# A change to a kernel

A Trainium2 kernel in raw Bass. Each change is traced through the code before it is run; then its result is given, and at the end why.

## The inputs

From the reference program:

~~~python
D_MODEL = 1024
BATCH = 1
SEQ = 1024
DEPTH = 2
GRID_W = 64
CTX_LEN = 256
HEAD_DIM = 64
EPS = 1e-6
NEG_INF = -1e30
A_HEADS = 8
A_KV_HEADS = 2
A_GROUP = A_HEADS // A_KV_HEADS
A_WINDOW = 128
A_BLOCK = 128
A_WIDTH = A_HEADS * HEAD_DIM
A_KV_WIDTH = A_KV_HEADS * HEAD_DIM
ROPE_BASE = 10000.0
B_GROUPS = 4
B_WIDTH = B_GROUPS * HEAD_DIM
CONV_W = 3
R_HEADS = 4
R_WIDTH = R_HEADS * HEAD_DIM
R_CHUNK = 128
F_GROUPS = 4
F_WIDTH = F_GROUPS * HEAD_DIM
N_BRANCH = 4
IN_NAMES = ("a_q", "a_k", "a_v", "a_z", "b_u", "b_b", "b_c", "b_z", "r_q", "r_k", "r_v", "r_z", "f_u", "f_z", "merge")
IN_SIZES = (A_WIDTH, A_KV_WIDTH, A_KV_WIDTH, A_WIDTH, B_WIDTH, B_WIDTH, B_WIDTH, B_WIDTH,
            R_WIDTH, R_WIDTH, R_WIDTH, R_WIDTH, F_WIDTH, F_WIDTH, N_BRANCH * D_MODEL)
IN_WIDTH = sum(IN_SIZES)
CTX_KV_NAMES = ("a_k", "a_v", "r_k", "r_v")
kernel_name = "hybrid_gated_branch_diffusion_trunk"
_drawn_inputs = setup_inputs
def setup_inputs(seed: int = 0) -> dict:
    key = jax.random.key(seed)
    ks = jax.random.split(key, 18)
    f32 = jnp.float32
    def nrm(k, shape, scale):
        return jax.random.normal(k, shape, f32) * scale
    decay_base = jnp.log(2.0 ** (5.0 + jnp.arange(R_HEADS, dtype=f32)) - 1.0)
    return {
        "x": nrm(ks[0], (BATCH, SEQ, D_MODEL), 1.0),
        "c": nrm(ks[1], (BATCH, D_MODEL), 1.0),
        "ctx": nrm(ks[2], (BATCH, CTX_LEN, D_MODEL), 1.0),
        "c_ctx": nrm(ks[3], (D_MODEL,), 1.0),
        "w_ada": nrm(ks[4], (DEPTH, D_MODEL, 3 * D_MODEL), 0.5 * D_MODEL ** -0.5),
        "b_ada": nrm(ks[5], (DEPTH, 3 * D_MODEL), 0.02),
        "norm_pre": 1.0 + nrm(ks[6], (DEPTH, D_MODEL), 0.05),
        "norm_post": 1.0 + nrm(ks[7], (DEPTH, D_MODEL), 0.05),
        "w_in": nrm(ks[8], (DEPTH, D_MODEL, IN_WIDTH), D_MODEL ** -0.5),
        "attn_sink": nrm(ks[9], (DEPTH, A_HEADS), 0.5),
        "conv_w": nrm(ks[10], (DEPTH, CONV_W, B_WIDTH), CONV_W ** -0.5),
        "conv_b": nrm(ks[11], (DEPTH, B_WIDTH), 0.02),
        "ret_decay": decay_base + nrm(ks[12], (DEPTH, 2, R_HEADS), 0.1),
        "w_o_attn": nrm(ks[13], (DEPTH, A_WIDTH, D_MODEL), A_WIDTH ** -0.5),
        "w_o_conv": nrm(ks[14], (DEPTH, B_WIDTH, D_MODEL), B_WIDTH ** -0.5),
        "w_o_ret": nrm(ks[15], (DEPTH, R_WIDTH, D_MODEL), R_WIDTH ** -0.5),
        "w_o_fourier": nrm(ks[16], (DEPTH, F_WIDTH, D_MODEL), F_WIDTH ** -0.5),
        "w_out": nrm(ks[17], (DEPTH, D_MODEL, D_MODEL), D_MODEL ** -0.5),
    }
def setup_inputs(seed=0):
    import zlib
    import numpy as np
    out = dict(_drawn_inputs(seed))
    spreads = {}
    factors = {'norm_post': 2.73, 'attn_sink': 8.0, 'conv_b': 8.0}
    for name, (base, spread) in spreads.items():
        noise = np.random.default_rng([zlib.crc32(name.encode()), seed]).standard_normal(out[name].shape)
        drawn = base * np.exp(spread * noise) if base else spread * noise
        out[name] = __import__('jax').numpy.asarray(drawn.astype(out[name].dtype))
    for name, factor in factors.items():
        out[name] = (out[name] * factor).astype(out[name].dtype)
    return out
~~~

## The kernel

This version passes the check below. Parts that the changes do not touch are left out, as marked.

~~~python
from contextlib import ExitStack
import concourse.bass as bass
from concourse import mybir
import numpy as np
F32 = mybir.dt.float32
F32R = mybir.dt.float32r
BF16 = mybir.dt.bfloat16
ALU = mybir.AluOpType
ACT = mybir.ActivationFunctionType
AX = mybir.AxisListType
P = 128
D = 1024
KT = D // P
SEQ = 1024
# ... lines 15 to 17 left out
HD = 64
# ... lines 19 to 21 left out
RH = 4
SCALE = HD ** -0.5
UNIT = 512
RING = 4
# ... lines 26 to 28 left out
A_Q, A_K, A_V, A_Z, B_U, B_B, B_C, B_Z, R_Q, R_K, R_V, R_Z, F_U, F_Z, MERGE = (
    0, 4, 5, 6, 10, 12, 14, 16, 18, 20, 22, 24, 26, 28, 30)
Z_A, Z_B, Z_R, Z_F, ZT = 0, 4, 6, 8, 10
FILL = (R_Z, R_Z + 1, F_Z, F_Z + 1)
# ... lines 33 to 35 left out
        self.layer, self.ctx, self.full = layer, ctx, full
        self.s = 1 if ctx else 0
        self.T = CTX if ctx else SEQ
        self.BW = min(512, self.T)
        self.NB = self.T // self.BW
        self.NT = self.T // P
# ... lines 42 to 46 left out
        self.done = 0 if ctx else 1 if layer else self.NB
class Count:
    def __init__(self, eng):
        self.eng, self.n, self.i, self.per = eng, {}, None, {}
    def now(self, name, more=0):
        v = self.n.get(name, 0) + more
        if self.i is not None and self.per.get(name):
            return self.i * self.per[name] + v
        return v
    def take(self, name, by=1):
        self.n[name] = self.n.get(name, 0) + by
        return self.now(name)
    def up(self, name, by=1):
        self.n[name] = self.n.get(name, 0) + by
        return by
    def skip(self, name, by):
        self.n[name] = self.n.get(name, 0) + by
    def loop(self, times, body, **per):
        before = dict(self.n)
# ... lines 66 to 73 left out
def tables():
    out = {}
    n = np.arange(SEQ)
    half = HD // 2
    inv = (10000.0 ** (-np.arange(0, half, 2, dtype=np.float64) / half)).astype(np.float32)
    pos = np.stack([n // GRID_W, n % GRID_W]).astype(np.float32)
    p = np.arange(P) % HD
    axis, r = p // 32, p % 32
    ang = (pos[axis] * inv[r % 16][:, None]).astype(np.float64)
    sign = np.where(r < 16, -1.0, 1.0)[:, None]
    out["rope"] = np.stack([np.cos(ang), sign * np.sin(ang)], 1).astype(np.float32)
    k = np.arange(CTX)
    a = 2 * np.pi * (np.outer(k, k) % CTX) / CTX
# ... lines 87 to 93 stand in the diff
    for s, size in enumerate((SEQ, CTX)):
        norm = (size * HD) ** -0.5
        for g in range(2):
            bd[s, g * HD:(g + 1) * HD, 0, g * HD:(g + 1) * HD] = np.cos(a) * norm
            bd[s, g * HD:(g + 1) * HD, 1, g * HD:(g + 1) * HD] = -np.sin(a) * norm
    out["dft_head"] = bd.astype(np.float32)
    i, j = np.arange(P)[:, None], np.arange(P)[None, :]
    out["mask"] = np.stack([np.where(j >= i, 0, NEG), np.where(j <= i, 0, NEG)], 1).astype(np.float32)
    out["ident"] = np.eye(P, dtype=np.float32)
    xidx = np.where(i < HD, j + 1, P - j)
    out["ret"] = np.stack([np.maximum(j - i, 0), SCALE * (j >= i), np.maximum(i - j, 0), SCALE * (i >= j), xidx], 1).astype(np.float32)
    sel = np.zeros((P, 2), np.float32)
# ... lines 106 to 110 left out
def trunk(nc, a, out):
    with ExitStack() as ctx:
        def at(name, shape, offset, dt=F32):
            words = int(np.prod(shape[1:])) * (1 if dt != BF16 else 0.5)
            assert SBUF_START + 4 * (offset + words) <= 229368, name
            return nc.alloc_sbuf_tensor_at(name, shape, dt, offset=SBUF_START + 4 * offset)
# ... lines 117 to 119 left out
        RAW = Z + 2 * ZT * 512
        raw = at("w_raw", [P, RING, UNIT], RAW)
        w_hi = at("w_hi", [P, RING, UNIT], RAW + 2048, F32R)
        w_lo = at("w_lo", [P, RING, UNIT], RAW + 4096, F32R)
        W = RAW + 6144
# ... lines 125 to 215 left out
        r_stat = at("r_stat", [P, 4, 8 * RH], W + 12352)
        r_e = at("r_exp", [P, RH, 2, P], W + 16384)
        r_tab = at("r_table", [P, 5, P], W + 17408)
# ... lines 219 to 224 stand in the diff
        y_post = at("y_post", [P, KT, 512], W)
        x_post = at("x_post", [P, KT, 512], W + 4096)
        y_first = at("y_post_first", [P, KT, SEQ], 0)
        x_post_first = at("x_post_first", [P, KT, SEQ], 8192)
# ... lines 229 to 233 left out
        ps = ctx.enter_context(nc.psum_tensor("ps", [P, 8, 512], F32))
        x_mid = nc.dram_tensor("x_mid", (SEQ, D), F32, kind="Internal").ap()
# ... lines 236 to 255 left out
        sem = {n: ctx.enter_context(nc.semaphore(n)) for n in names}
        landed = [ctx.enter_context(nc.semaphore(f"w_landed{r}")) for r in range(RING)]
        x_in = [ctx.enter_context(nc.semaphore(f"x_in{t}")) for t in range(SEQ // P)]
# ... lines 259 to 274 left out
        units, tile_no, raw_no, turned_no = 0, {}, {}, {}
        for n, p in enumerate(passes):
            p.tiles = [*range(R_Z), *FILL, F_U, F_U + 1] if p.full else [A_K, A_V, R_K, R_K + 1, R_V, R_V + 1]
            for t in p.tiles:
                tile_no[n, t] = len(tile_no)
                if t < A_Z or B_C <= t < B_Z or R_Q <= t < R_Z:
                    raw_no[n, t] = len(raw_no)
                if t in (A_V, R_V, R_V + 1):
# ... lines 283 to 292 stand in the diff
        total_units = units
        def feeds_next(p, b):
            return not p.ctx and p.layer + 1 < DEPTH and b == 0
# ... lines 296 to 345 left out
        def _(eng):
# ... lines 347 to 362 left out
            def cols(w, k0, col, kk=4):
                return w[k0 * P:(k0 + kk) * P, bass.ds(eng.snap(col), P)].rearrange("(k p) n -> p k n", p=P)
            k4 = {"k": 4, "n": P}
            def tiles(l, first, count):
                w = a["w_in"][l]
                def body(i):
                    for t in range(2):
                        for u in range(2):
                            load(cols(w, 4 * u, i * (2 * P) + (first + t) * P), k4)
# ... lines 372 to 379 left out
            def fourier(p):
                if p.ctx:
                    for n in range(2):
# ... lines 383 to 389 stand in the diff
                l = p.layer
                wo = ((a["w_o_attn"][l], 0), (a["w_o_rest"][l], 0), (a["w_o_rest"][l], 2), (a["w_o_rest"][l], 2))
                def body(i, start=0, more=False):
                    for j in range(4):
                        for u in range(2):
                            load(cols(a["w_in"][l], 4 * u, i * P + (start + MERGE + 8 * j) * P), k4)
                        w, k0 = wo[j]
                        load(cols(w, k0, i * P + start * P), k4)
# ... lines 398 to 423 left out
        def _(eng):
            tally = Count(eng)
            eng.sem_inc(sem["w_split"], tally.up("w_split", RING))
            def low(r):
                eng.wait_ge(sem["w_high"], tally.take("w_high"))
                eng.tensor_tensor(w_lo[:, r, :], raw[:, r, :], w_hi[:, r, :].bitcast(F32),
                                  ALU.subtract).then_inc(sem["w_split"], tally.up("w_split"))
# ... lines 431 to 477 left out
            def norm(p):
# ... lines 479 to 481 left out
                for b in range(p.done, p.NB):
                    for k in range(0, KT, 2):
                        eng.wait_ge(sem["hT_high"], tally.take("hT_high"))
                        c = slice(p.h0 + b * p.BW, p.h0 + (b + 1) * p.BW)
                        eng.tensor_tensor(hT[1][:, k, c], n_tmp[:, k % 4, 0:p.BW], hT[0][:, k, c].bitcast(F32),
                                          ALU.subtract).then_inc(sem["hT_low"], tally.up("hT_low"))
                        tally.skip("hT_high", 1)
            first = 0
# ... lines 490 to 501 left out
        def _(eng):
            tally = Count(eng)
            eng.sem_inc(sem["w_used"], tally.up("w_used", RING))
# ... lines 505 to 507 left out
            def mm(dst, lhsT, rhs, start, stop):
                return eng.matmul(dst, lhsT, rhs, start=start, stop=stop)
            def slot():
                eng.wait_ge(sem["w_split"], tally.take("w_split"))
                unit[0] += 1
                return (unit[0] - 1) % RING
            def three(dst, a_hi, a_lo, b_hi, b_lo, start, stop):
                mm(dst, a_hi, b_hi, start, False)
                mm(dst, a_hi, b_lo, False, False)
                return mm(dst, a_lo, b_hi, False, stop)
            def modulation(l):
                eng.wait_ge(sem["silu_c"], tally.take("silu_c"))
                for k in range(KT):
                    eng.wait_ge(ada_in[k], 16)
                    for n in range(6):
                        ins = mm(ps[0:2, n, :], sT[:, :, k], w_ada[:, k, n * 512:(n + 1) * 512], k == 0, k == KT - 1)
# ... lines 524 to 558 left out
                            last.then_inc(sem["w_used"], tally.up("w_used"))
# ... lines 560 to 581 left out
                                    last.then_inc(sem["w_used"], tally.up("w_used"))
# ... lines 583 to 715 left out
            def retention(p, fill):
                order = outside_in(p)[::-1]
                def scores(i):
                    c = slice(order[i] * P, (order[i] + 1) * P)
                    for h in range(RH):
                        rows = slice(h % 2 * HD, h % 2 * HD + HD)
# ... lines 722 to 747 left out
                            last.then_inc(sem["ret_yT"], tally.up("ret_yT"))
                project(p, 2, between=turn_outputs)
            def fourier(p):
# ... lines 751 to 778 stand in the diff
                    eng.wait_ge(sem["y_out"], tally.now("y_out", 1 - p.TB))
                def body(i, first=False, more=False, turn=False):
                    for j, (tile, count) in enumerate(BRANCH):
                        eng.wait_ge(sem["gate"], tally.take("gate"))
                        for u in range(2):
                            r = slot()
                            for k in range(4):
                                kk, w = 4 * u + k, slice(k * P, (k + 1) * P)
                                last = three(ps[:, j % 2, 0:p.BW], w_hi[:, r, w], w_lo[:, r, w],
                                             hT[0][:, kk, at_], hT[1][:, kk, at_], kk == 0, kk == KT - 1)
                            last.then_inc(sem["w_used"], tally.up("w_used"))
# ... lines 790 to 804 left out
                        last.then_inc(sem["w_used"], tally.up("w_used"))
                        for k in range(2 * j, 2 * j + 2) if more else ():
                            r = slot()
                            mm(ps[0:4, 4, :], s4[:, k, :], w_hi[:, r, :], k == 0, False)
                            mm(ps[0:4, 4, :], s4[:, k, :], w_lo[:, r, :], False, k == KT - 1).then_inc(
                                sem["w_used"], tally.up("w_used"))
# ... lines 811 to 830 left out
                for half in range(2):
# ... lines 832 to 839 left out
                    for k in range(KT):
# ... lines 841 to 864 left out
                        last.then_inc(sem["w_used"], tally.up("w_used"))
# ... lines 866 to 924 left out
        def _(eng):
# ... lines 926 to 934 left out
            def act(dst, src, func=ACT.Copy, **kw):
                return eng.activation(dst, src, func, **kw)
            def split_high(count):
                for _ in range(count):
                    if split[0] >= total_units:
                        return
                    r = split[0] % RING
                    split[0] += 1
                    eng.wait_ge(landed[r], tally.take(f"w_landed{r}", 16))
                    eng.wait_ge(sem["w_used"], tally.take("w_used"))
                    act(w_hi[:, r, :], raw[:, r, :]).then_inc(sem["w_high"], tally.up("w_high"))
# ... lines 946 to 1015 left out
            def evacuate(p, t, dst, func=ACT.Copy, **kw):
# ... lines 1017 to 1024 left out
                eng.wait_ge(sem["w_used"], tally.take("w_used__done", 2))
                first = 6 + tile_no[p.n, t] % 2 if p.late else fill_bank(p, t) if t in FILL else 2 * (tile_no[p.n, t] % 2)
                act(dst, banks(first, p), func, **kw).then_inc(sem["proj_out"], tally.up("proj_out"))
            def queries_high(p, t):
# ... lines 1029 to 1033 left out
                for hh in range(2):
                    rows = slice(hh * HD, hh * HD + HD)
# ... lines 1036 to 1126 left out
            def states(p):
                if p.full:
                    tile_range(p, FILL[0], FILL[0] + 1)
                into, first = ret_store(p)[3], 6 if p.late else 2
                for i, n in enumerate(outside_in(p)):
                    eng.wait_ge(sem["inc"], tally.take("inc"))
                    act(into[:, n, :, :], ps[:, first + i % 2, 0:RH * HD].rearrange("p (h d) -> p h d", h=RH)).then_inc(sem["inc_saved"], tally.up("inc_saved"))
# ... lines 1134 to 1137 left out
            def retention(p):
                order = outside_in(p)[::-1]
                eng.dma_start(f_bd[:, :], a["dft_head"][p.s].rearrange("p c n -> p (c n)")).then_inc(sem["head_in"], tally.up("head_in", 16))
# ... lines 1141 to 1148 left out
                for i, n in enumerate(order):
                    eng.wait_ge(sem["ret_y"], tally.take("ret_y"))
                    for h in range(RH):
                        ins = act(r_y[:, n, h, :], ps[:, 2 + i % 2, h * HD:(h + 1) * HD],
                                  accum_out=r_stat[:, 0, n * RH + h:n * RH + h + 1])
                        ins.then_inc(sem["ret_y_saved"], tally.up("ret_y_saved")) if h == RH - 1 else ins.then_inc(
# ... lines 1155 to 1157 left out
                for i in range(p.NT - 2, p.NT):
                    squares(i)
                tile_range(p, FILL[3], FILL[3] + 1)
                eng.wait_ge(sem["ret_var"], tally.take("ret_var"))
# ... lines 1162 to 1172 stand in the diff
                    act(yT[1][0][:, tile:tile + count, 0:p.BW], src).then_inc(sem["y_hi"], tally.up("y_hi"))
            def sources(p, b):
                src = (a["ctx"][0] if p.ctx else a["x"][0]) if p.layer == 0 else (c_mid if p.ctx else x_mid)
                dst = (out[0] if p.layer == DEPTH - 1 else x_mid) if not p.ctx else c_mid
                rows = slice(b * p.BW, (b + 1) * p.BW)
                return [m[rows, :].rearrange("(t p) n -> p t n", p=P) for m in (src, dst)]
# ... lines 1179 to 1185 left out
            def merge(p, b):
# ... lines 1187 to 1190 left out
                if latent:
                    behind, part = (latent, 1) if p.opens else (passes[p.n + 1], 0)
# ... lines 1193 to 1201 left out
                def body(i, first=False, more=False):
                    for j in range(4):
# ... lines 1204 to 1208 left out
                        eng.wait_ge(sem["w_used"], tally.take("w_used__done", 2))
                        eng.wait_ge(sem["opart_free"], tally.take("opart_free"))
                        act(tmp[:, j % 2, 0:p.BW], ps[:, j % 2, 0:p.BW], ACT.Sigmoid).then_inc(sem["gate"], tally.up("gate"))
# ... lines 1212 to 1225 left out
                    if more:
                        eng.wait_ge(sem["w_used"], tally.now("w_used__done"))
                        act(n_row[0:4, :], ps[0:4, 4, :]).then_inc(sem["ada_row"], tally.up("ada_row"))
                def loop(times, more):
                    units = 20 if more else 12
# ... lines 1231 to 1243 left out
                def out_squares(half):
                    eng.wait_ge(sem["w_used"], tally.take("w_used__done", 8))
# ... lines 1246 to 1251 left out
                if on:
                    eng.wait_ge(sem["w_used"], tally.now("w_used__done"))
# ... lines 1254 to 1343 left out
        def _(eng):
# ... lines 1345 to 1347 left out
            eng.sem_inc(sem["four_done"], tally.up("four_done", 2))
# ... lines 1349 to 1354 left out
            def tt(dst, x, y, op=ALU.mult):
                return eng.tensor_tensor(dst, x, y, op)
            def constants():
                eng.wait_ge(sem["const_in"], tally.take("const_in", 48))
                eng.tensor_copy(ident_r[:, :], ident[:, :]).then_inc(sem["dve_own"], tally.up("dve_own"))
                eng.tensor_copy(mask_r[:, :, :], m_mask[:, :, :]).then_inc(sem["dve_own"], tally.up("dve_own"))
                eng.wait_ge(sem["dve_own"], tally.now("dve_own"))
# ... lines 1362 to 1365 left out
                eng.tensor_scalar(lt[:, 1, :], decay[:, :], -1.0, None, ALU.mult).then_inc(sem["dve_own"], tally.up("dve_own"))
                eng.wait_ge(sem["dve_own"], tally.now("dve_own"))
# ... lines 1368 to 1371 left out
                    eng.tensor_scalar(zeta[:, :, :], zeta[:, :, :], SCALE, None, ALU.mult).then_inc(sem["dve_own"], tally.up("dve_own"))
# ... lines 1373 to 1379 left out
                eng.tensor_scalar(lt[:, 4, :], lt[:, 2, :], -1.0, None, ALU.add).then_inc(sem["dve_own"], tally.up("dve_own"))
                eng.wait_ge(sem["dve_own"], tally.now("dve_own"))
                tt(lt[:, 4, :], lt[:, 1, :], lt[:, 4, :], ALU.subtract).then_inc(sem["dve_own"], tally.up("dve_own"))
                eng.wait_ge(sem["dve_own"], tally.now("dve_own"))
                eng.reciprocal(lt[:, 5, :], lt[:, 2, :]).then_inc(sem["dve_own"], tally.up("dve_own"))
                eng.wait_ge(sem["dve_own"], tally.now("dve_own"))
                tt(lt[:, 4, :], lt[:, 4, :], lt[:, 5, :]).then_inc(sem["dve_own"], tally.up("dve_own"))
                eng.wait_ge(sem["dve_own"], tally.now("dve_own"))
            def log_gamma_last():
                eng.wait_ge(sem["log_ln"], tally.take("log_ln"))
                tt(lt[:, 4, :], lt[:, 4, :], lt[:, 3, :], ALU.add).then_inc(sem["dve_own"], tally.up("dve_own"))
                eng.wait_ge(sem["dve_own"], tally.now("dve_own"))
                eng.tensor_scalar(lt[:, 5, :], decay[:, :], 0.0, None, ALU.min).then_inc(sem["dve_own"], tally.up("dve_own"))
                eng.wait_ge(sem["dve_own"], tally.now("dve_own"))
                tt(lg[:, :], lt[:, 5, :], lt[:, 4, :], ALU.subtract).then_inc(sem["dve_own"], tally.up("dve_own"))
                eng.wait_ge(sem["dve_own"], tally.now("dve_own"))
                eng.tensor_copy(lgd[0:HD, :], lg[0:HD, 0:RH]).then_inc(sem["dve_own"], tally.up("dve_own"))
                eng.wait_ge(sem["dve_own"], tally.now("dve_own"))
                eng.tensor_copy(lgd[HD:P, :], lg[HD:P, RH:2 * RH]).then_inc(sem["log_gamma"], tally.up("log_gamma"))
            def next_modulation():
                cols = n_cols[:, :, :, :].rearrange("p n c r -> p (n c) r")
                for s in range(2):
                    tt(n_sum[:, s, :], cols[:, :, s], cols[:, :, 2 + s], ALU.add).then_inc(sem["dve_own"], tally.up("dve_own"))
                eng.wait_ge(sem["dve_own"], tally.now("dve_own"))
                for s in range(2):
                    tt(n_sum[:, s, :], n_sum[:, s, :], n_bias[:, :], ALU.add).then_inc(sem["dve_own"], tally.up("dve_own"))
                eng.wait_ge(sem["dve_own"], tally.now("dve_own"))
                for s in range(2):
                    ins = tt(n_gate[:, s, :], n_sum[:, s, 2 * KT:3 * KT], n_post[:, :])
                    ins.then_inc(sem["gate_cols"], tally.up("gate_cols")) if s else ins.then_inc(sem["dve_own"], tally.up("dve_own"))
                for s in range(2):
                    eng.tensor_copy(mod[:, s, 1, :], n_sum[:, s, 0:KT]).then_inc(sem["dve_own"], tally.up("dve_own"))
                    eng.scalar_tensor_tensor(mod[:, s, 0, :], n_sum[:, s, KT:2 * KT], 1.0, gpre[:, :],
                                                  ALU.add, ALU.mult).then_inc(sem["dve_own"], tally.up("dve_own"))
            def modulation(p):
                eng.wait_ge(sem["silu_c"], tally.take("silu_c"))
                for s in range(2):
                    eng.tensor_copy(s4[:, :, s], sT[:, s, :]).then_inc(sem["dve_own"], tally.up("dve_own"))
                eng.wait_ge(sem["dve_own"], tally.now("dve_own"))
                for s in range(2):
                    tt(s4[:, :, 2 + s], sT[:, s, :], s4[:, :, s].bitcast(F32), ALU.subtract).then_inc(sem["dve_own"], tally.up("dve_own"))
# ... lines 1421 to 1431 left out
                cols = ps[:, 6, 0:4 * KT].rearrange("p (k s) -> p k s", s=2)
                for s in range(2):
                    eng.tensor_copy(mod[:, s, 1, :], cols[:, 0:KT, s]).then_inc(sem["dve_own"], tally.up("dve_own"))
                    eng.scalar_tensor_tensor(mod[:, s, 0, :], cols[:, KT:2 * KT, s], 1.0, gpre[:, :],
                                                  ALU.add, ALU.mult).then_inc(sem["dve_own"], tally.up("dve_own"))
                eng.wait_ge(sem["dve_own"], tally.now("dve_own"))
# ... lines 1438 to 1444 left out
                eng.reciprocal(n_stat[:, 0, at_], n_stat[:, 2, at_]).then_inc(sem["dve_own"], tally.up("dve_own"))
                eng.wait_ge(sem["dve_own"], tally.now("dve_own"))
# ... lines 1447 to 1461 left out
            def low_part(p, b, k):
                c = slice(p.h0 + b * p.BW, p.h0 + (b + 1) * p.BW)
                eng.wait_ge(sem["hT_high"], tally.take("hT_high"))
                ins = tt(hT[1][:, k, c], n_tmp[:, k % 4, 0:p.BW], hT[0][:, k, c].bitcast(F32), ALU.subtract)
# ... lines 1466 to 1490 left out
            def to(p, t, outs, last=True):
# ... lines 1492 to 1495 left out
                    eng.stream_shuffle(turned[:, 0:p.T], src[:, 0:p.T], [(i + 16) % 32 for i in range(32)]).then_inc(sem["dve_own"], tally.up("dve_own"))
                    eng.wait_ge(sem["dve_own"], tally.now("dve_own"))
                    table = rope_a if t <= A_K else rope
                    tt(src[:, 0:p.T], src[:, 0:p.T], table[:, 0, :]).then_inc(sem["dve_own"], tally.up("dve_own"))
                    tt(turned[:, 0:p.T], turned[:, 0:p.T], table[:, 1, :]).then_inc(sem["dve_own"], tally.up("dve_own"))
                    eng.wait_ge(sem["dve_own"], tally.now("dve_own"))
                for n, (dst, row, rows) in enumerate(outs):
                    x = src[row:row + rows, 0:p.T]
                    ins = eng.tensor_copy(dst, x) if p.ctx else tt(dst, x, turned[row:row + rows, 0:p.T], ALU.add)
                    ins.then_inc(sem["raw_free"], tally.up("raw_free")) if last and n == len(outs) - 1 else ins.then_inc(sem["dve_own"], tally.up("dve_own"))
            def split_queries(p, t):
# ... lines 1507 to 1511 left out
                for hh in range(2):
                    rows, other = slice(hh * HD, hh * HD + HD), slice(HD - hh * HD, P - hh * HD)
                    for dst, n0, n in queries(2 * t + hh, p.T):
                        ins = tt(dst[other, :], src[rows, n0:n0 + n], dst[rows, :].bitcast(F32), ALU.subtract)
# ... lines 1516 to 1526 left out
            def a_keys(p):
# ... lines 1528 to 1534 left out
                for which in range(2):
                    outs = halves(kx[:, 0, which, :], kx[:, 1, which, :])
                    for n, (dst, row, rows) in enumerate(outs):
                        src = key[row:row + rows, :]
                        if which == 0:
                            ins = eng.tensor_copy(dst, src)
                        else:
                            high = kx[row:row + rows, row // HD, 0, :]
                            ins = tt(dst, src, high.bitcast(F32), ALU.subtract)
# ... lines 1544 to 1565 left out
            def attention(p):
# ... lines 1567 to 1582 left out
                def low(g, c):
                    blocks = chunk(p, steps[2 * g][0], c)
                    if blocks:
# ... lines 1586 to 1589 left out
                        tt(pT_lo[:, 2 * c:2 * c + blocks, heads_of(g), :], turned_chunk(c, blocks), high, ALU.subtract).then_inc(
                            sem[f"pT_low{c}"], tally.up(f"pT_low{c}"))
                def add_halves(g):
# ... lines 1593 to 1595 left out
                    for half in range(2):
                        rows = slice(half * HD, half * HD + HD)
                        ins = tt(o_sum[rows, g % 2, :, :], ps[0:HD, 7, :].rearrange("p (h n) -> p h n", h=4)[:, half::2, :],
                                 o_low[:, half::2, :], ALU.add)
                        ins.then_inc(sem["out_sum"], tally.up("out_sum")) if half else ins.then_inc(
# ... lines 1601 to 1623 left out
            def convolution(p):
                for j in range(2):
# ... lines 1626 to 1633 left out
                    eng.tensor_scalar(y, u[:, 1:1 + p.T], convw[:, j, 0:1], convw[:, j, 3:4], ALU.mult, ALU.add).then_inc(sem["dve_own"], tally.up("dve_own"))
                    eng.wait_ge(sem["dve_own"], tally.now("dve_own"))
                    eng.scalar_tensor_tensor(y, u[:, 2:2 + p.T], convw[:, j, 1:2], y, ALU.mult, ALU.add).then_inc(sem["dve_own"], tally.up("dve_own"))
                    eng.wait_ge(sem["dve_own"], tally.now("dve_own"))
                    eng.scalar_tensor_tensor(y, u[:, 3:3 + p.T], convw[:, j, 2:3], y, ALU.mult, ALU.add).then_inc(sem["dve_own"], tally.up("dve_own"))
# ... lines 1639 to 1645 left out
            def decay_tables():
                eng.wait_ge(sem["ret_exp"], tally.take("ret_exp", RH))
                for d in range(2):
                    side = r_tab[:, 1 + 2 * d, :].unsqueeze(1).to_broadcast([P, RH, P])
                    tt(r_e[:, :, d, :], r_e[:, :, d, :], side).then_inc(sem["dve_own"], tally.up("dve_own"))
                eng.wait_ge(sem["dve_own"], tally.now("dve_own"))
                tt(dt_[:, :, :], r_e[:, :, 0, :], r_e[:, :, 1, :], ALU.add).then_inc(sem["dve_own"], tally.up("dve_own"))
            def scan(p, d, s):
                rows = slice(d * HD, (d + 1) * HD)
# ... lines 1655 to 1657 left out
                for h in range(RH):
                    eng.scalar_tensor_tensor(new[:, h, :], r_prev[rows, order[s], h, :], gch[rows, h:h + 1],
                                             r_inc[rows, order[s], h, :], ALU.mult, ALU.add).then_inc(
                                                 sem["dve_own"], tally.up("dve_own"))
            def states(p):
                r_prev, r_kz = ret_store(p)[2], ret_store(p)[4]
                for d in range(2):
                    rows = slice(d * HD, (d + 1) * HD)
                    dst = r_prev[rows, d * (p.NT - 1), :, :]
                    (eng.memset(dst, 0.0) if p.ctx else eng.tensor_copy(dst, state_c[rows, :, :])).then_inc(sem["dve_own"], tally.up("dve_own"))
# ... lines 1668 to 1671 left out
                for i in range(p.NT):
                    eng.wait_ge(sem["k_turned"], tally.take("k_turned"))
                    k = ps[:, i % 2 + (4 if p.late else 0), 0:RH * HD].rearrange("p (h d) -> p h d", h=RH)
                    for d in range(2):
                        ins = tt(r_kz[:, i % 2, :, d, :], k, zeta[:, d, :].unsqueeze(2).to_broadcast([P, RH, HD]))
                        ins.then_inc(sem["kz"], tally.up("kz")) if d else ins.then_inc(sem["dve_own"], tally.up("dve_own"))
# ... lines 1678 to 1681 left out
            def last_states(p, i):
                s = p.NT // 2 + i
                if s < (p.NT if p.ctx else p.NT - 1):
# ... lines 1685 to 1687 left out
            def retention(p):
                order = outside_in(p)[::-1]
                def center(i):
                    n = order[i]
                    m = slice(n * RH, (n + 1) * RH)
                    eng.wait_ge(sem["ret_y_saved"], tally.take("ret_y_saved"))
                    eng.tensor_scalar(r_stat[:, 0, m], r_stat[:, 0, m], 1.0 / HD, None, ALU.mult).then_inc(sem["dve_own"], tally.up("dve_own"))
                    eng.wait_ge(sem["dve_own"], tally.now("dve_own"))
                    tt(r_y[:, n, :, :], r_y[:, n, :, :], r_stat[:, 0, m].unsqueeze(2).to_broadcast([P, RH, HD]),
                       ALU.subtract).then_inc(sem["ret_mean"], tally.up("ret_mean"))
                for i, n in enumerate(order):
                    eng.wait_ge(sem["sT"], tally.take("sT"))
                    if i > 1:
                        eng.wait_ge(sem["ret_y"], tally.take("ret_y"))
                    for h in range(2):
                        ins = tt(r_sc[:, i % 2, h::2, :],
                                 ps[:, h, 0:2 * P].rearrange("p (j n) -> p j n", j=2), dt_[:, h::2, :])
                        ins.then_inc(sem["sc"], tally.up("sc")) if h else ins.then_inc(sem["dve_own"], tally.up("dve_own"))
# ... lines 1706 to 1709 left out
                for i in range(p.NT - 2, p.NT):
# ... lines 1711 to 1714 left out
                eng.tensor_scalar(r_stat[:, 1, 0:m], r_stat[:, 3, 0:m], 1.0 / HD, EPS, ALU.mult, ALU.add).then_inc(sem["ret_var"], tally.up("ret_var"))
# ... lines 1716 to 1719 left out
                for b in range(p.NB):
                    g, c = slice(b * p.TB * RH, (b + 1) * p.TB * RH), slice(b * p.TB, (b + 1) * p.TB)
                    y = r_y[:, c, :, :].rearrange("p c h d -> p (c h) d")
                    tt(y, y, r_stat[:, 0, g].unsqueeze(2).to_broadcast([P, p.TB * RH, HD])).then_inc(sem["ret_norm"], tally.up("ret_norm"))
                def fold(j):
                    if not p.ctx:
# ... lines 1726 to 1732 stand in the diff
                    for j in range(2):
                        eng.wait_ge(sem["ret_yT"], tally.take("ret_yT"))
                        zz = z_pass[p.s][:, b, Z_R + j, :]
# ... lines 1736 to 1744 stand in the diff
                for part in range(1 if p.ctx else 2):
                    for j in range(2):
                        places = z_tile(p, Z_F + j)[:, :, 0, :]
                        if not p.ctx:
                            places = places[:, :, part::2]
# ... lines 1750 to 1756 stand in the diff
                    tt(yT[1][1][:, tile:tile + count, 0:p.BW], z_pass[p.s][:, b, tile:tile + count, :],
                            yT[1][0][:, tile:tile + count, 0:p.BW].bitcast(F32), ALU.subtract).then_inc(sem["y_split"], tally.up("y_split"))
            def merge(p, b):
                tmp = tmp_blk[b]
                eng.wait_ge(sem["y_split"], tally.now("y_split"))
                acc = tmp[:, 2, 0:p.BW]
                ada, latent = feeds_next(p, b), normed_early(p, b)
                if latent:
                    behind, part = (latent, 1) if p.opens else (passes[p.n + 1], 0)
                def early_norm(i, j):
                    if i == 1 and j == 3:
                        mean(latent, 0)
                    if i == 2 and j == 3:
                        one_over_root(latent, 0)
                        if latent.layer:
                            eng.wait_ge(sem["x_out"], 16 * (passes[0].NT + p.TB))
# ... lines 1773 to 1779 left out
                def body(i, more=False):
                    at_ = slice(i, i + 1) if ada or latent else bass.ds(i, 1)
                    for j in range(4):
# ... lines 1783 to 1787 left out
                        eng.wait_ge(sem["w_used"], tally.take("w_used__done", 3))
# ... lines 1789 to 1792 left out
                        else:
# ... lines 1794 to 1796 left out
                            tt(acc, acc, t, ALU.add).then_inc(sem["dve_own"], tally.up("dve_own"))
# ... lines 1798 to 1806 left out
                    eng.tensor_copy(tot[0][:, at_, 0:p.BW], acc.unsqueeze(1)).then_inc(sem["dve_own"], tally.up("dve_own"))
                    eng.wait_ge(sem["dve_own"], tally.now("dve_own"))
                    tt(tot[1][:, at_, 0:p.BW], acc.unsqueeze(1),
                            tot[0][:, at_, 0:p.BW].bitcast(F32), ALU.subtract).then_inc(sem["tot_done"], tally.up("tot_done"))
# ... lines 1811 to 1831 left out
                for half in range(2):
                    eng.wait_ge(sem["w_used"], tally.take("w_used__done", KT))
# ... lines 1834 to 1837 left out
                tt(stat[:, 1, 4:4 + p.TB], stat[:, 0, 0:p.TB], stat[:, 0, 4:4 + p.TB], ALU.add).then_inc(sem["dve_own"], tally.up("dve_own"))
                eng.wait_ge(sem["dve_own"], tally.now("dve_own"))
                eng.tensor_scalar(stat[:, 1, 0:p.TB], stat[:, 1, 4:4 + p.TB], 1.0 / D, EPS, ALU.mult, ALU.add).then_inc(sem["out_mean"], tally.up("out_mean"))
# ... lines 1841 to 1845 left out
                for t in range(p.TB):
                    at_ = slice(2 * t, 2 * t + 2)
                    eng.scalar_tensor_tensor(new_tokens(p, b)[:, at_, :], y[:, at_, :], stat[:, 1, t:t + 1], x[:, at_, :], ALU.mult, ALU.add).then_inc(sem["x_new"], tally.up("x_new"))
# ... lines 1849 to 1916 left out
~~~

## The check

Each version is built for the chip and then run in the instruction-level simulator with its race detector on. The run must end, and the outputs must be finite and agree with the reference within bounds. A version can fail by a data race, a semaphore race, a deadlock, NaN or inf, wrong values, a read of memory that it has not written, or a refusal by the build. The simulator fills memory that was never written with NaN and refuses most reads of bytes that still belong to an earlier tile.

## Change 1, to the kernel above

~~~diff
--- before.py
+++ after.py
@@ -87,7 +87,9 @@
     out["dft_c"] = np.stack([np.cos(a), np.sin(a)]).astype(np.float32)
     n, m = np.arange(SEQ // 2), np.arange(SEQ // 2)
     a = np.stack([2 * np.pi * (np.outer(n, 2 * m + odd) % SEQ) / SEQ for odd in range(2)])
-    out["dft_x"] = np.stack([np.cos(a), np.sin(a)], 1).astype(np.float32)
+    a = np.stack([np.cos(a), np.sin(a)], 1)[:, :, 0:SEQ // 4]
+    a[:, 1, 0] = 1 - 2 * (m % 2)
+    out["dft_x"] = a.astype(np.float32)
     k = np.arange(HD)
     a = 2 * np.pi * (np.outer(k, k) % HD) / HD
     bd = np.zeros((2, P, 2, P), np.float64)
@@ -219,6 +221,7 @@
         f_u = at("f_uT", [P, 2, SEQ], W)
         f_ab = [at("f_ab_hi", [P, 8, 2, 2, P], W + 2048, F32R), at("f_ab_lo", [P, 8, 2, 2, P], W + 6144, F32R)]
         f_fold = at("f_fold", [P, 2, 2, 512], W + 10240)
+        f_sides = at("f_sides", [P, 2, 2, 2, 256], W + 4096)
         f_bd = at("f_head", [P, 2 * P], W + 12544)
         yT = {1: [at("yT_hi", [P, ZT, 512], W, F32R), at("yT_lo", [P, ZT, 512], W + 5120, F32R)]}
         tot = [at("total_hi", [P, KT, 512], W + 10240, F32R), at("total_lo", [P, KT, 512], W + 14336, F32R)]
@@ -283,10 +286,12 @@
                     turned_no[n, t] = len(turned_no)
             p.n = n
             p.units = 2 * len(p.tiles)
+            p.dft = 2 if p.ctx else 8
+            p.heads = p.NT if p.ctx else 4
             p.stage = passes[n - 1].stage + passes[n - 1].stages if n else 1
             p.stages = 0 if p.late else 8 if p.ctx or p.kept else 7
             if p.full:
-                p.units += (2 if p.ctx else 16) + p.NB * (12 * KT + 2 * KT)
+                p.units += p.dft + p.NB * (12 * KT + 2 * KT)
                 if not p.ctx and p.layer + 1 < DEPTH:
                     p.units += ADA_COLS * KT
             units += p.units
@@ -383,7 +388,7 @@
                         load(a["dft_c"][:, n * P:(n + 1) * P, :].rearrange("c p n -> p c n"), {"c": 2, "n": 256})
                     return
                 for odd in range(2):
-                    for n in range(4):
+                    for n in range(2):
                         for c in range(2):
                             load(a["dft_x"][odd, c, n * P:(n + 1) * P, :])
             def merge(p, b):
@@ -751,28 +756,48 @@
                 eng.wait_ge(sem["proj_out"], 2 + tile_no[p.n, F_U + 1] + 1)
                 eng.wait_ge(sem["head_in"], tally.take("head_in", 16))
                 if not p.ctx:
-                    eng.wait_ge(sem["folded"], tally.take("folded", 2))
+                    latent_fourier(p)
+                    return
                 for n in range(p.NT):
                     eng.wait_ge(sem["four_done"], tally.take("four_done"))
                     for j in range(2):
-                        u = f_u[:, j, n * P:(n + 1) * P] if p.ctx else f_fold[:, j, n // 4, n % 4 * P:(n % 4 + 1) * P]
-                        last = mm(ps[:, 4 + n % 2, j * 256:(j + 1) * 256], u, f_bd[:, :], True, True)
+                        last = mm(ps[:, 4 + n % 2, j * 256:(j + 1) * 256], f_u[:, j, n * P:(n + 1) * P], f_bd[:, :], True, True)
                     last.then_inc(sem["four"], tally.up("four"))
                 eng.wait_ge(sem["four_done"], tally.now("four_done", 2))
-                parts = 1 if p.ctx else 2
-                for part in range(parts):
-                    for n in range(p.NT // parts):
+                r = slot()
+                for n in range(p.NT):
+                    for c in range(2):
+                        if n and not c:
+                            r = slot()
+                        w = slice(c * p.BW, (c + 1) * p.BW)
+                        for j in range(2):
+                            last = three(ps[:, 4 + j, 0:p.BW], f_ab[0][:, n, j, c, :], f_ab[1][:, n, j, c, :], w_hi[:, r, w],
+                                         w_lo[:, r, w], n == 0 and c == 0, n == p.NT - 1 and c == 1)
+                    last.then_inc(sem["w_used"], tally.up("w_used"))
+            def latent_fourier(p):
+                for j in range(2):
+                    eng.wait_ge(sem["folded"], tally.take("folded"))
+                    for x in range(p.heads):
+                        side, rows = x // 2, slice(x % 2 * P, (x % 2 + 1) * P)
                         for c in range(2):
-                            if not p.ctx or c == 0:
-                                r = slot()
-                            w = slice(c * p.BW, (c + 1) * p.BW) if p.ctx else slice(0, 512)
-                            m = p.NT // parts * part + n
+                            cols = slice(j * 256 + c * P, j * 256 + (c + 1) * P)
+                            last = mm(ps[:, 4 + x, cols], f_sides[:, j, side, c, rows], f_bd[:, c * P:(c + 1) * P], True, True)
+                            if x == 0 and c:
+                                last = mm(ps[0:1, 4 + x, cols], f_fold[:, j, 0, 256:257], f_bd[:, 0:P], False, True)
+                        if j:
+                            last.then_inc(sem["four"], tally.up("four"))
+                done = tally.now("four_done", 2)
+                tally.skip("four_done", p.heads)
+                for part in range(2):
+                    eng.wait_ge(sem["four_done"], done + 2 * part + 2)
+                    for n in range(2):
+                        for c in range(2):
+                            r = slot()
                             for j in range(2):
-                                last = three(ps[:, 4 + 2 * part + j, 0:p.BW], f_ab[0][:, m, j, c, :],
-                                             f_ab[1][:, m, j, c, :], w_hi[:, r, w], w_lo[:, r, w],
-                                             n == 0 and c == 0, n == p.NT // parts - 1 and c == 1)
-                            if not p.ctx or c == 1:
-                                last.then_inc(sem["w_used"], tally.up("w_used"))
+                                last = three(ps[:, 4 + 2 * part + j, :], f_ab[0][:, 2 * part + n, j, c, :],
+                                             f_ab[1][:, 2 * part + n, j, c, :], w_hi[:, r, :], w_lo[:, r, :],
+                                             n == 0 and c == 0, n == 1 and c == 1)
+                            last.then_inc(sem["w_used"], tally.up("w_used"))
             def merge(p, b):
                 at_, early = slice(p.h0 + b * p.BW, p.h0 + (b + 1) * p.BW), normed_early(p, b)
                 if b:
@@ -1162,11 +1187,11 @@
                 act(r_stat[:, 2, 0:p.NT * RH], r_stat[:, 1, 0:p.NT * RH], ACT.Sqrt).then_inc(sem["ret_root"], tally.up("ret_root"))
                 tile_range(p, F_U, F_Z)
             def fourier(p):
-                for n in range(p.NT):
+                for n in range(p.heads):
                     eng.wait_ge(sem["four"], tally.take("four"))
-                    act(f_ab[0][:, n, :, :, :].rearrange("p j c n -> p (j c n)"), ps[:, 4 + n % 2, :]).then_inc(sem["four_hi"], tally.up("four_hi"))
-                split_high(2 if p.ctx else 16)
-                tally.skip("w_used__done", 2 if p.ctx else 16)
+                    act(f_ab[0][:, n, :, :, :].rearrange("p j c n -> p (j c n)"), ps[:, 4 + n, :]).then_inc(sem["four_hi"], tally.up("four_hi"))
+                split_high(p.dft)
+                tally.skip("w_used__done", p.dft)
             def gated_high(p, b):
                 for tile, count in BRANCH:
                     src = z_pass[p.s][:, b, tile:tile + count, :]
@@ -1726,7 +1751,20 @@
                         placed(p, F_U + j)
                         first, second = f_u[:, j, 0:512], f_u[:, j, 512:1024]
                         tt(f_fold[:, j, 0, :], first, second, ALU.add).then_inc(sem["dve_own"], tally.up("dve_own"))
-                        tt(f_fold[:, j, 1, :], first, second, ALU.subtract).then_inc(sem["folded"], tally.up("folded"))
+                        tt(f_fold[:, j, 1, :], first, second, ALU.subtract).then_inc(sem["dve_own"], tally.up("dve_own"))
+                        for side in range(2):
+                            eng.wait_ge(sem["dve_own"], tally.now("dve_own", 2 * side - 1))
+                            ahead, back = f_fold[:, j, side, 1:256], f_fold[:, j, side, 511:256:-1]
+                            if side == 0:
+                                eng.memset(f_sides[:, j, 0, 1, 0:1], 0.0).then_inc(sem["dve_own"], tally.up("dve_own"))
+                            eng.tensor_copy(f_sides[:, j, side, side, 0:1], f_fold[:, j, side, 256 * side:256 * side + 1]).then_inc(
+                                sem["dve_own"], tally.up("dve_own"))
+                            if side:
+                                eng.tensor_copy(f_sides[:, j, 1, 0, 0:1], f_fold[:, j, 1, 0:1]).then_inc(sem["dve_own"], tally.up("dve_own"))
+                            for c in range(2):
+                                ins = tt(f_sides[:, j, side, c, 1:256], ahead, back, ALU.subtract if c != side else ALU.add)
+                                ins.then_inc(sem["folded"], tally.up("folded")) if side and c else ins.then_inc(
+                                    sem["dve_own"], tally.up("dve_own"))
                 fold(0)
                 placed(p, R_Z + 1)
                 for b in range(p.NB):
@@ -1736,9 +1774,9 @@
                         tt(zz, ps[:, 4 + 2 * j + b, 0:p.BW], zz).then_inc(sem["ret_done"], tally.up("ret_done"))
                 fold(1)
             def fourier(p):
-                for n in range(p.NT):
+                for n in range(p.heads):
                     eng.wait_ge(sem["four_hi"], tally.take("four_hi"))
-                    tt(f_ab[1][:, n, :, :, :].rearrange("p j c n -> p (j c n)"), ps[:, 4 + n % 2, :],
+                    tt(f_ab[1][:, n, :, :, :].rearrange("p j c n -> p (j c n)"), ps[:, 4 + n, :],
                             f_ab[0][:, n, :, :, :].bitcast(F32).rearrange("p j c n -> p (j c n)"), ALU.subtract).then_inc(sem["four_done"], tally.up("four_done"))
                 placed(p, F_Z + 1)
                 eng.wait_ge(sem["w_used"], tally.now("w_used__done", units_of(p)))
@@ -1750,7 +1788,7 @@
                         tt(places, ps[:, 4 + 2 * part + j, 0:p.BW].rearrange("p (b n) -> p b n", b=p.NB),
                            places).then_inc(sem["dve_own"], tally.up("dve_own"))
             def units_of(p):
-                return 2 * MERGE + (2 if p.ctx else 16)
+                return 2 * MERGE + p.dft
             def gated_low(p, b):
                 for tile, count in BRANCH:
                     eng.wait_ge(sem["y_hi"], tally.take("y_hi"))
~~~

### Trace

**Step 1, the diff by hunk.**
- `tables`: `dft_x` keeps n = 0..255 of 512, and sine row 0 becomes 1 - 2*(m % 2).
- SBUF: `f_sides`, 2048 words at W+4096.
- Passes: `p.dft` is 2 or 8, `p.heads` is 2 or 4, and the unit totals follow.
- Loader: 2 odd x 2 n x 2 c = 8 units.
- PE `fourier`: the context path is kept. New `latent_fourier` uses banks 4..7 and `folded`, `four`, `four_done`.
- ACT and DVE `fourier`: bank 4 + n, `p.heads` trips.
- DVE `fold`: second fold into `f_sides`, with `dve_own` and `folded`.
- `units_of`: uses `p.dft`.

**Step 2, table and arithmetic.** After the stack, `a` is [2, 2, 512, 512] and is cut to [2, 2, 256, 512]; `a[:, 1, 0]` is [2, 512], so the (512,) sign row broadcasts. Even outputs: n and 512-n have equal cosines and opposite sines. Odd outputs: opposite cosines and equal sines. `ALU.subtract if c != side else ALU.add` gives side 0 add, subtract and side 1 subtract, add, as needed. `ahead` is 1..255 and `back` is 511..257, 255 elements each, pairing 1 with 511 and 255 with 257.

Element 256: for even outputs it needs the cosine head times the sign row. `f_sides` sine element 0 is 0.0, and the extra matmul with `f_bd[:, 0:P]` adds it on PSUM row 0. For odd outputs, `f_fold[:, j, 1, 256:257]` goes into the sine slot and meets the sine head. Element 0 is copied to the cosine slot on both sides. The values are right if the code runs.

**Step 3, units.** The loader order is odd, n, c. The PE calls `slot()` in order part, n, c: 8 slots. ACT splits `p.dft` = 8, and `units_of` gives 60 + 8. In the context path `slot()` is called for n=0 and again for n=1, c=0, 2 in all. These counts agree.

**Step 4, SBUF place.** `f_ab_hi` spans W+2048..W+6144, 512 words per head block. Four latent blocks end at W+4096, exactly where `f_sides` begins; it ends at W+6144. `f_ab_lo` begins there. No overlap with the live Fourier buffers. Does `fold(0)` overwrite a live retention buffer such as `r_y`? Its placement is in the lines left out; this stays unresolved and carries no verdict.

**Step 5, PSUM groups.** In bank 4 the c=1 matmul has start True and writes 128 columns. The next, start False, goes to `ps[0:1, 4, cols]`. The Trainium skill's PSUM page says a matmul without `first_mm` adds where the bit is set; the preceding matmul set quadrant 0 for these columns. The j=1 start clears bits, but j=0 data is complete and stays. M=1 with 128 moving columns fits within a bank. This closes on `f_fold[:, j, 0, 256:257], f_bd[:, 0:P], False, True`.

**Step 6, `four_done`.** DVE seeds 2. After the context pass the PE tally is 2 and the semaphore reaches 4. In the first latent pass `done` = 4: part 0 waits 6 (heads 0, 1 read, banks 4, 5 free) and part 1 waits 8 (heads 2, 3). `skip` makes the tally 6; the next latent pass has `done` = 8. The counts match. ACT's `four_hi` precedes each DVE read, so both readers are covered.

**Step 7, banks 4..7 against retention output.** DVE runs `fold(0)`, then reads `ps[:, 4 + 2 * j + b, 0:p.BW]`, then `fold(1)`. Formerly the PE waited for both `folded` increments, hence after those reads. Now its j=0 trip waits once, for `fold(0)` only, then writes banks 4..7. Is something else ordering them? The context path writes bank 4 without any `folded` wait, so some order could come from project or evacuation lines, which are left out. This is a possible race, not proved, and lies behind the first `folded` increment.

**Step 8, the waits inside `fold(0)` on DVE.** Let the tally of `dve_own` be V before the first fold.
- `tt(f_fold[:, j, 0, :], ..., ALU.add)` increments: V+1.
- `tt(f_fold[:, j, 1, :], ..., ALU.subtract)` increments: V+2.
- side 0: `eng.wait_ge(sem["dve_own"], tally.now("dve_own", 2 * side - 1))` has more = -1, so it waits V+1. This covers the plane-0 write, which side 0 reads.
- side 0 then issues the memset (V+3), one `tensor_copy` (V+4), `tt` c=0 (V+5) and `tt` c=1 (V+6). For c=1 the test `side and c` is 0, so it increments `dve_own`.
- side 1: more = 2*1 - 1 = +1. `now` returns `self.n.get(name, 0) + more` = V+6+1 = V+7.

Can the semaphore reach V+7? `up` counts every issued increment at the moment it is written, so all increments before the wait sum to V+6. The next one is the `tensor_copy` of `f_sides[:, 1, 1, 0:1]` that follows the wait in the same DVE queue.

**Step 9, could the tally be short of the real value?** `self.i` matters only inside `Count.loop`; `fold` is called directly in `retention`, so no multiple of a trip is added. Could another engine increment `dve_own`? Every printed increment of it is a DVE instruction paired with `tally.up("dve_own")`, and the repeated waits at `tally.now("dve_own")` rely on it holding DVE's own count exactly. No printed line supplies an extra one. The demand of V+7 is one above the total, whatever the timing.

**Step 10, consequence.** DVE stops at side 1 of `fold(0)` in the first latent pass. `folded` is incremented only at side 1, c=1, so the PE waits at `eng.wait_ge(sem["folded"], tally.take("folded"))`, and nothing reaches DVE. The context pass is unaffected because `fold` does this work only under `if not p.ctx`.

**Step 11, remaining places.** The reversed slice has step -1 on an SBUF input. The VectorE page names step ±1 for a fast mode, so a reversed step exists in hardware. All partition starts are 0, so no quadrant issue arises. The one-element memset and copies write distinct elements from the 1:256 ranges, so no extra wait is needed between them.

**Step 12, weighing.** The certain fault is the self-wait for V+7, met in every schedule at the first latent fold. The bank 4..7 question of step 7 would come only after `folded` rises, which never happens. The unseen placement of step 4 could give a race earlier at side 0, but no printed line shows it. The forecast is a deadlock.

Verdict before the run: it deadlocks (chance of passing: 3 in 100).

### Result

The version deadlocked.

~~~text
DeadlockException: Deadlock detected!
simulate(): machine quiescent with 10 timeline(s) still parked — deadlock:
  Core 0: DVE waits for an instruction of its own.
  The program has branches, so an instruction said to be still to come may never run.
  Core 0: DVE is stuck at I-19699 (TensorCopy, kernel.py:1760): dve_own (Sem101) is 292 and must be >= 293. DVE I-19699 (TensorCopy, kernel.py:1760) would add 1, but DVE is stuck at it; 329 more instructions would add to it.
  Core 0: SP is stuck at I-552 (DMACopy, kernel.py:364): w_split (Sem103) is 241 and must be >= 242. PL I-1940 (TensorTensor, kernel.py:434) adds 1 on each pass of its loop, and PL is stuck in that loop at I-1944; 37 more instructions would add to it.
  Core 0: PE is stuck at I-7149 (EventSemaphore, just before kernel.py:514): ret_done (Sem180) is 2 and must be >= 6. DVE I-19705 (TensorTensor, kernel.py:1381) would add 1, but comes 5 instructions after I-19699, where DVE is stuck; 7 more instructions would add to it.
  Core 0: PL is stuck at I-1944 (TensorTensor, kernel.py:434): w_high (Sem102) is 237 and must be >= 238. ACT I-15643 (Activation, kernel.py:961) would add 1, but comes 6 instructions after I-1
~~~

## Trying a fix

Step 8 found it: DVE's `dve_own` stands at 292, which is V+6 with V = 286, and the side 1 `tensor_copy` I-19699 must see 293, which it would itself supply. `side - 1` keeps V+1 for side 0 and asks V+6 for side 1.

~~~diff
--- before.py
+++ after.py
@@ -1754,5 +1754,5 @@
                         tt(f_fold[:, j, 1, :], first, second, ALU.subtract).then_inc(sem["dve_own"], tally.up("dve_own"))
                         for side in range(2):
-                            eng.wait_ge(sem["dve_own"], tally.now("dve_own", 2 * side - 1))
+                            eng.wait_ge(sem["dve_own"], tally.now("dve_own", side - 1))
                             ahead, back = f_fold[:, j, side, 1:256], f_fold[:, j, side, 511:256:-1]
                             if side == 0:
~~~

Side 1 now waits only for increments already issued, and V+6 includes the plane 1 write. PE's stop at `ret_done` 6 suggests that the retention reads are ordered before banks 4 to 7 are written, easing step 7. The one-row accumulation and the unseen buffers under `f_sides` are first fully exercised now. A pass is likely, with a race or a refused matmul as the main risk. Chance of passing: 76 in 100.

The patched version stopped with an error in the simulator.

~~~text
RuntimeError: I-7153: start=False matmul into ps outside an open accumulation group in that PSUM bank (none started, already stopped, or the data belongs to another group): missing start=True?
~~~

### A second try, on top of the first

The run shows the first fault gone: PE now passes `folded` and meets one that the self-wait hid. The message refuses I-7153, a `start=False` matmul. In `latent_fourier`, at x = 0 and c = 1, the `f_sides` matmul is issued with True, True, so its group is already stopped. The change then adds element 256 with False, True into `ps[0:1, 4, cols]`. Step 5 weighed only the written-bits, not this order. A repair can leave the first matmul's group open and close it with the second. Closing it on one row would leave other partitions of the group to an earlier, unstopped matmul, so the second should cover the same region. DVE can zero `f_fold[:, j, 0, 257:384]` once side 0 has read it. Then `256:384` is a 128-column operand whose first column alone is non-zero. No other printed matmul adds to a stopped group.

~~~diff
--- before.py
+++ after.py
@@ -782,7 +782,7 @@
                         for c in range(2):
                             cols = slice(j * 256 + c * P, j * 256 + (c + 1) * P)
-                            last = mm(ps[:, 4 + x, cols], f_sides[:, j, side, c, rows], f_bd[:, c * P:(c + 1) * P], True, True)
+                            last = mm(ps[:, 4 + x, cols], f_sides[:, j, side, c, rows], f_bd[:, c * P:(c + 1) * P], True, x > 0 or c == 0)
                             if x == 0 and c:
-                                last = mm(ps[0:1, 4 + x, cols], f_fold[:, j, 0, 256:257], f_bd[:, 0:P], False, True)
+                                last = mm(ps[:, 4 + x, cols], f_fold[:, j, 0, 256:384], f_bd[:, 0:P], False, True)
                         if j:
                             last.then_inc(sem["four"], tally.up("four"))
@@ -1762,4 +1762,5 @@
                             if side:
                                 eng.tensor_copy(f_sides[:, j, 1, 0, 0:1], f_fold[:, j, 1, 0:1]).then_inc(sem["dve_own"], tally.up("dve_own"))
+                                eng.memset(f_fold[:, j, 0, 257:384], 0.0).then_inc(sem["dve_own"], tally.up("dve_own"))
                             for c in range(2):
                                 ins = tt(f_sides[:, j, side, c, 1:256], ahead, back, ALU.subtract if c != side else ALU.add)
~~~

Both matmuls now name the same 128 by 128 region: one opens the group, the other closes it. Partition 0 gains element 256 and the rest gain zero. The memset follows the side 1 wait, which covers side 0's reads, and precedes the `folded` increment in DVE order; its own increment is tallied. No space is added. What remains is a later race or wrong value in code not yet run, chiefly around banks 4 to 7 and left-out placements. Chance of passing: 80 in 100.

The patched version passed the check.

The run confirms that the self-wait and the stopped group are mended together in the simulator; it was not run on a chip. The wait is cured: V+6 is more than the V+2 that side 1's own reads need, but the new memset needs side 0's reads behind it. The change is kept whole. The 128-column operand and the altered stop flag were not tested apart, so the need for the former is not proven. The first forecast's ordering by `ret_done` guessed at left-out lines.

## Why change 1 failed

The deciding rule comes from the code: `up` has already counted every issued increment, so with DVE the only incrementer a positive addend asks for one not yet issued. Before the change `fold` had no such wait: on DVE nothing in it read `f_fold` back, and the PE was held by `folded`. A chip would hang too, since the semaphore can never reach the value; the Trainium skill's "Debugging Trainium Hangs" names unsatisfiable waits as a cause.

The second rule comes from the simulator's message: for matmuls issued as here, with `start` and `stop` alone, a `start=False` matmul must fall in an accumulation group of its bank that is still open. Before the change each head matmul was a complete group, True and True, and nothing was added to it. For a chip this is another matter. The Trainium skill's PSUM page says that setting `last_mm` has no observable effect and that the written-bits decide, so step 5's sum would likely have come out there. The second patch therefore likely only meets the simulator's rule: apart from adding zeros, it computes the same sum.

The trace in hindsight. The forecast was right, by the right cause. Step 8 decided it.

Step 10 is false in "the PE waits at" the `folded` wait: the message has PE at `ret_done`, 2 against 6.

Step 8 misnames the copy as `f_sides[:, 1, 1, 0:1]`; it is `f_sides[:, 0, 1, 1, 0:1]`.

Step 7's doubt rested on left-out lines. The 6 is two context plus four latent `ret_done` increments, the reads among banks 4 to 7, so that wait likely protects those banks in both versions; the patched version ran clean. Step 4's placement doubt is answered for the simulator only by that pass.

Step 5's account of the written-bits holds, but it closed too soon: the matmul before the one-row matmul already carried stop True. The second run refused that order, which the deadlock had hidden.

To carry over. When an engine waits on its own semaphore through a running tally with an offset, count the increments already issued at each trip of the unrolled loop: a positive offset with no other incrementer hangs, and any other must still cover the earlier reads and writes that the next instruction depends on. When a matmul is added behind another one, check that the earlier one leaves its group open, as well as the written-bits.
